# A change to a kernel

A Trainium2 kernel in Tile. Each change is traced through the code before it is run; then its result is given, and at the end why.

## The inputs

From the reference program:

~~~python
D_MODEL = 1024
BATCH = 1
SEQ = 1024
DEPTH = 2
N_A_LAYERS = DEPTH // 2
N_B_LAYERS = DEPTH - N_A_LAYERS
S5_GROUP = 16
S5_GROUPS = D_MODEL // S5_GROUP
S5_STATE = 64
DT_MIN = 0.001
DT_MAX = 0.1
SB_HEADS = 16
SB_HEAD_DIM = D_MODEL // SB_HEADS
Q_BLOCK = 128
D_FF = 4 * D_MODEL
DEEPNORM_ALPHA = (2.0 * DEPTH) ** 0.25
DEEPNORM_BETA = (8.0 * DEPTH) ** -0.25
LN_EPS = 1e-5
kernel_name = "s5_stickbreaking_yoco_deepnorm"
~~~

The reference program's inputs, by name, type and shape:

~~~text
x: float32 [1, 1024, 1024]
s5_w_in: float32 [1, 1024, 1024]
s5_lambda_re: float32 [1, 64, 64]
s5_lambda_im: float32 [1, 64, 64]
s5_b_re: float32 [1, 64, 64, 16]
s5_b_im: float32 [1, 64, 64, 16]
s5_c_re: float32 [1, 64, 16, 64]
s5_c_im: float32 [1, 64, 16, 64]
s5_d: float32 [1, 1024]
s5_log_step: float32 [1, 64]
s5_w_glu: float32 [1, 1024, 1024]
s5_b_glu: float32 [1, 1024]
s5_w_out: float32 [1, 1024, 1024]
sb_w_kv: float32 [1024, 2048]
sb_w_q: float32 [1, 1024, 1024]
sb_w_out: float32 [1, 1024, 1024]
mlp_w1: float32 [2, 1024, 4096]
mlp_b1: float32 [2, 4096]
mlp_w2: float32 [2, 4096, 1024]
mlp_b2: float32 [2, 1024]
ln_mix_g: float32 [2, 1024]
ln_mix_b: float32 [2, 1024]
ln_mlp_g: float32 [2, 1024]
ln_mlp_b: float32 [2, 1024]
~~~

## The kernel

This version passes the check below. Parts that the changes do not touch are left out, as marked.

~~~python
import math
from contextlib import ExitStack
import concourse.bass as bass
import concourse.tile as tile
from concourse import mybir
from concourse.masks import make_identity
from concourse._compat import with_exitstack
F32 = mybir.dt.float32
F32R = mybir.dt.float32r
AF = mybir.ActivationFunctionType
ALU = mybir.AluOpType
PSUM = bass.MemoryType.PSUM
DRAM = bass.MemoryType.DRAM
P = 128
D = 1024
S = 1024
KD = D // P
FF = 4096
NG = 64
NST = 64
GH = 16
T8 = 8
NC = S // T8
HEADS = 16
HD = 64
HF = 512
ALPHA = 4.0 ** 0.25
EPS = 1e-5
LAG = 2
NP = FF // P // 2
CH = 4
TWO_PI = 2.0 * math.pi
# ... lines 33 to 35 left out
MAGIC = 1.5 * 2.0 ** 23
PI_IN = 3.1415925
GELU_C = math.sqrt(2.0 / math.pi)
GELU_A = 0.044715
@with_exitstack
def trunk(ctx, tc, A, out):
    nc = tc.nc
    act, dve, pool, pe, dma = nc.scalar, nc.vector, nc.gpsimd, nc.tensor, nc.sync
    cst = ctx.enter_context(tc.tile_pool(name="cst", bufs=1))
    drp = ctx.enter_context(tc.tile_pool(name="drp", bufs=1, space=DRAM))
    acts = ctx.enter_context(ExitStack())
    actp = acts.enter_context(tc.tile_pool(name="actp", bufs=4))
    def mkpool(st, name, bufs, space=None, side=None):
        kw = {"space": space} if space is not None else {}
        if side:
            kw["side"] = side
        return st.enter_context(tc.tile_pool(name=name, bufs=bufs, reuse_waits="tile", **kw))
    ident = cst.tile([P, P], F32, name="ident")
    make_identity(nc, ident)
    ones = cst.tile([P, 1], F32, name="ones")
    dve.memset(ones, 1.0)
    warm = cst.tile([P, 1], F32, name="warm")
    act.copy(warm, ones)
    nhalf = cst.tile([P, 1], F32, name="nhalf")
    dve.memset(nhalf, -0.5)
    bglu = cst.tile([P, KD], F32, name="bglu")
    b1s = [cst.tile([P, FF // P], F32, name=f"b1_{l}") for l in range(2)]
    def load_biases():
        dma.dma_start(bglu, A["b_glu"])
        for l in range(2):
            dma.dma_start(b1s[l], A["b1"][l])
    x2_d = drp.tile([S, D], F32, name="x2_d")
    x_d = [drp.tile([S, D], F32, name=f"xm{l}_d") for l in range(2)]
    h_d = drp.tile([NP, 7, P, HF], F32, name="h_d")
    v_d = drp.tile([HEADS, KD, P, P], F32R, name="v_d")
    o_d = drp.tile([2, D, S], F32, name="o_d")
    class Act:
        def __init__(self, pl, tag, name):
            self.t = [pl.tile([P, KD // 2, S], F32R, tag=tag, name=f"{name}{q}") for q in range(2)]
        def __getitem__(self, i):
            k = i[1]
            q = (k.start if isinstance(k, slice) else k) // 4
            k = slice(k.start - 4 * q, k.stop - 4 * q) if isinstance(k, slice) else k - 4 * q
            return self.t[q][(i[0], k) + tuple(i[2:])]
    def act_tiles(pl, tag, name):
        return [Act(pl, tag, f"{name}_{x}") for x in "hl"]
    def half(h):
        return slice(h * HF, (h + 1) * HF)
    def tok(t):
        return slice(t * P, (t + 1) * P)
    def dense_fm(ps, w, xa, ks=range(KD), hs=(0, 1)):
        for k in ks:
            wh, wl = w[k]
            for h in hs:
                pe.matmul(ps[h], wh, xa[0][:, k, half(h)], start=(k == 0), stop=False)
            for h in hs:
                pe.matmul(ps[h], wh, xa[1][:, k, half(h)], start=False, stop=False)
            for h in hs:
                pe.matmul(ps[h], wl, xa[0][:, k, half(h)], start=False, stop=(k == KD - 1))
    def dense_tm(ps, xa, t, ws, ks=range(KD)):
        for k in ks:
            wh, wl = ws[k]
            pe.matmul(ps, xa[0][:, k, tok(t)], wh, start=(k == 0), stop=False)
            pe.matmul(ps, xa[0][:, k, tok(t)], wl, start=False, stop=False)
            pe.matmul(ps, xa[1][:, k, tok(t)], wh, start=False, stop=(k == KD - 1))
    def split(hi, lo, src):
        act.copy(hi, src)
        dve.tensor_sub(lo, src, hi)
    def load_w(pl, src, name, cols=D, raw=None, tag="w"):
        out = []
        for c in range(cols // HF):
            t = pl.tile([P, 2, HF], F32R, tag=tag, name=f"w_{name}{c}")
            r = raw
            if r is None:
                r = raws[-1].tile([P, HF], F32, tag="raw", name=f"r_{name}{c}")
                dma.dma_start(r, src[:, c] if len(src.shape) == 3 else src[:, half(c)])
            split(t[:, 0], t[:, 1], r)
            out.append((t[:, 0], t[:, 1]))
        return out
    raws = []
    class Slots:
        def __init__(self, pools):
            self.pools, self.n = pools, 0
        def load(self, src, name):
            return load_w(self.next(), src, name)
        def next(self):
            self.n += 1
            return self.pools[(self.n - 1) % len(self.pools)]
        def of(self, src, name):
            return load_w(self.next(), None, name, HF, src)[0]
    def rows2(w, j, cols):
        return w[2 * j * P:2 * (j + 1) * P, cols].rearrange("(a p) f -> p a f", p=P)
    def flat(ws):
        return sum(ws, [])
    def by_k(w):
        return [tuple(v[:, tok(q)] for v in c) for c in w for q in range(HF // P)]
    def bcast(pl, src, name, tag=None):
        t = pl.tile([P, D], F32, tag=tag or name, name=name)
        dma.dma_start(t, src.to_broadcast([P, D]))
        return t
    class LayerNorm:
        def __init__(self, pl, y, g, b, nm, last=False, dst=None):
            self.pl, self.y, self.g, self.b, self.nm, self.last, self.dst = pl, y, g, b, nm, last, dst
            self.st = pl.tile([P, 2, 6], F32, tag="bnst", name=f"st{nm}", bufs=4)
        def stats(self, *hs):
            for h in hs or (0, 1):
                dve.bn_stats(self.st[:, h], self.y[:, half(h)])
        def center(self):
            pl, y, nm = self.pl, self.y, self.nm
            mv = pl.tile([P, 2], F32, tag="bnmv", name=f"mv{nm}", bufs=4)
            dve.bn_aggr(mv, self.st)
            ve = pl.tile([P, 2], F32, tag="bnve", name=f"ve{nm}", bufs=4)
            dve.tensor_scalar(ve[:, 0:1], mv[:, 1:2], EPS, None, op0=ALU.add)
            dve.tensor_scalar(ve[:, 1:2], mv[:, 0:1], -1.0, None, op0=ALU.mult)
            self.rs = pl.tile([P, 1], F32, tag="bnrs", name=f"rs{nm}", bufs=4)
            pool.tensor_tensor(self.rs, ve[:, 0:1], nhalf, op=ALU.pow)
            for c in self.parts():
                act.activation(y[:, c], y[:, c], AF.Identity, bias=ve[:, 1:2])
        def parts(self):
            return [half(0), half(1)] if self.last else [slice(0, D)]
        def scale(self):
            y = self.y
            for c in self.parts():
                dve.scalar_tensor_tensor(y[:, c], y[:, c], self.rs, self.g[:, c], op0=ALU.mult, op1=ALU.mult)
                dve.tensor_add(y[:, c], y[:, c], self.b[:, c])
                if self.dst is not None:
                    dma.dma_start(self.dst[:, c], y[:, c])
    def transpose(psp, tag, y, kq, nm):
        pt = psp.tile([P, 4, P], F32, tag=tag, name=f"pt{nm}")
        for k in range(4):
            pe.transpose(pt[:, k], y[:, tok(kq * 4 + k)], ident)
        return pt
    def transpose_split(psp, tag, y, t, xa, nm):
        for kq in range(2):
            pt = transpose(psp, tag, y, kq, f"{nm}_{t}{kq}")
            ks = slice(kq * 4, kq * 4 + 4)
            split(xa[0][:, ks, tok(t)], xa[1][:, ks, tok(t)], pt)
    class XOps:
        def __init__(self, pl, nm):
            self.nm, self.t2 = nm, {}
            self.op = {n_: self.two(pl, "act", n_) for n_ in ("B11", "B21", "B22")}
            self.ring = pl.tile([P, 2, 4, HF], F32, tag="act", name=f"{nm}ring")
        def two(self, pl, tag, n_):
            t = pl.tile([P, 2, KD // 2, HF], F32R, tag=tag, name=f"{self.nm}{n_}")
            return t[:, 0], t[:, 1]
        def put(self, psp, tag, n_, src, t):
            pt = psp.tile([P, 4, P], F32, tag=tag, name=f"pt{self.nm}{n_}{t}")
            for k in range(4):
                pe.transpose(pt[:, k], src[:, tok(k)], ident)
            h_, l_ = [v[:, :, tok(t % 4)] for v in self.op[n_]]
            split(h_, l_, pt)
        def first(self, psp, tag, y, t):
            for n_, h in (("B11", 0), ("B21", 1)):
                self.put(psp, tag, n_, y[t][:, half(h)], t)
        def more(self, tp_, tag):
            for n_ in ("T1", "T2", "T3", "T4"):
                self.op[n_] = self.two(tp_, tag, n_)
        def sums(self, y, t):
            a0, a1, b0, b1 = [y[t - 4 * j][:, half(h)] for j in (1, 0) for h in range(2)]
            dve.tensor_sub(a0, a0, b0)
            t2 = self.t2[t] = raws[-1].tile([P, HF], F32, tag="raw", name=f"{self.nm}t2{t}")
            dve.tensor_add(t2, a0, b1)
            dve.tensor_sub(b0, b1, b0)
            dve.tensor_sub(a1, t2, a1)
        def second(self, psp, tag, y, t):
            self.put(psp, tag, "B22", y[t][:, half(1)], t)
        def third(self, psp, tag, y, t):
            self.put(psp, tag, "T1", y[t - 4][:, half(0)], t)
            self.put(psp, tag, "T2", self.t2.pop(t), t)
            self.put(psp, tag, "T3", y[t][:, half(0)], t)
            self.put(psp, tag, "T4", y[t - 4][:, half(1)], t)
    gT = None
    glu, wbs = ExitStack(), ExitStack()
    with ExitStack() as ph:
# ... lines 210 to 215 left out
        NQ = 32
        def small(nm, shape=(P, NQ)):
            return pr.tile(list(shape), F32, tag=nm, name=nm)
        lr, li, ls = small("lr"), small("li"), small("ls")
        x_in = {}
        def load_x(k, h):
            x_in[k, h] = xp.tile([P, HF], F32, tag="xraw", name=f"xr{k}{h}")
            dma.dma_start(x_in[k, h], A["xT"][tok(k), half(h)])
        xs_ = ExitStack()
        xp = mkpool(xs_, "s5x", 6, side="right")
        rws = ExitStack()
        raws.append(mkpool(rws, "s5r", 3, side="right"))
        raw0 = raws[-1].tile([P, HF], F32, tag="raw", name="r_win000")
        dma.dma_start(raw0, A["w_in"][tok(0), half(0)])
        load_x(0, 0)
        for t_, n_ in ((ls, "ls"), (li, "li"), (lr, "lr")):
            dma.dma_start(t_, A[n_])
        load_x(0, 1)
        i32 = sp.tile([32, 32], F32, name="i32")
        dve.tensor_copy(i32, ident[0:32, 0:32])
        dsk = sp.tile([32, NG], F32, name="dsk")
        Dm = [sp.tile([P, 4, P], F32, name=f"Dm{x}") for x in range(1)]
        VTs = [sp.tile([P, 4, T8 + 1, GH], F32, name=f"VT{x}") for x in range(2)]
# ... lines 239 to 247 left out
        pool.tensor_tensor(dt, ec, ls, op=ALU.pow)
# ... lines 249 to 264 left out
        NS = 8
# ... lines 266 to 286 left out
        def cmul(o, a, b, n):
            u, w = t1[:, :n], t2[:, :n]
            dve.tensor_mul(u, a[0], b[0])
            dve.tensor_mul(w, a[1], b[1])
            dve.tensor_sub(o[0], u, w)
            dve.tensor_mul(u, a[0], b[1])
            dve.tensor_mul(w, a[1], b[0])
            dve.tensor_add(o[1], u, w)
        def bcn(x, n):
            return [v.unsqueeze(1).to_broadcast([P, n, NQ]) for v in x]
# ... lines 297 to 325 left out
        X1 = sp.tile([P, 8, 2, NQ], F32, name="X1")
        X2 = sp.tile([P, 8, 2, NQ], F32, name="X2")
        Q1 = sp.tile([P, 9, 2, NQ], F32, name="Q1")
        Q2 = sp.tile([P, 9, 2, NQ], F32, name="Q2")
        M8 = sp.tile([P, 2, NQ], F32, name="M8")
        for dst, srcs in ((X1, (pw[0], pw[1])), (X2, (npwi, pw[0])), (Q1, (pf[0], npfi)), (Q2, (npfi, npfr))):
# ... lines 332 to 334 left out
        TA = [sp.tile([P, 8, NQ], F32, name=f"TA{x}") for x in range(2)]
        TB = [sp.tile([P, 16, NQ], F32, name=f"TB{x}") for x in range(2)]
# ... lines 337 to 344 left out
        u_sb = [up_.tile([P, 32, T8, GH], F32, tag="u", name=f"u{n}") for n in range(2)]
        def load_w_in(n, k, raw=None):
            return load_w(wp, A["w_in"][tok(k), half(n)], f"win{n}{k}", HF, raw)[0]
        def u_mm(ps, w, k, j):
            pe.matmul(ps, xT[0][:, k, tok(j)], w[0], start=(k == 0), stop=False)
            pe.matmul(ps, xT[0][:, k, tok(j)], w[1], start=False, stop=False)
            pe.matmul(ps, xT[1][:, k, tok(j)], w[0], start=False, stop=(k == KD - 1))
        pbs = {}
        def load_bc(n):
            if n not in pbs:
                pbs[n] = sp.tile([P, 4, 4, GH], F32, tag="pb", name=f"pb{n}", bufs=2)
                dma.dma_start(pbs[n], A["s5bc"][n])
        def u_out(n, j, ps):
            act.copy(u_sb[n][:, :, j], ps.rearrange("p (g h) -> p g h", h=GH))
        with ExitStack() as ph2:
            psa = mkpool(ph2, "psa", 8, PSUM)
            ps = [psa.tile([P, HF], F32, tag="u", name=f"pa{j}") for j in range(T8)]
# ... lines 362 to 385 left out
        def outer_tables(i):
# ... lines 387 to 390 left out
            cc = tp.tile(sh, F32, tag="cc", name=f"cc{i}", bufs=1)
            sc = tp.tile(sh, F32, tag="sc", name=f"sc{i}", bufs=1)
            x1 = tp.tile(sh, F32, tag="ox", name=f"ox1{i}", bufs=1)
            x2 = tp.tile(sh, F32, tag="tv", name=f"ox2{i}", bufs=1)
# ... lines 395 to 402 left out
            for hh in range(2):
                r = slice(hh * 64, hh * 64 + 64)
                pair = []
                for tag, src in (("C", cc), ("S", sc)):
                    t_ = tp.tile([P, 4, NC], F32, tag=tag, name=f"{tag}{i}{hh}", bufs=2)
# ... lines 408 to 412 left out
        class Half:
            def __init__(self, n):
                self.n, self.i, self.hh = n, n // 2, n % 2
                self.nm = f"_{n}"
                self.qs = slice(self.i * 4, self.i * 4 + 4)
                self.g0 = 4 * n
            def t(self, tag, shape=(P, 4, NC), bufs=1):
                return tp.tile(list(shape), F32, tag=tag, name=f"{tag}{self.nm}", bufs=bufs)
            def coef(self, tabs, m):
                sh = [P, 4, m, GH]
                return [v[:, 0:m, self.hh, self.qs].rearrange("p m q -> p q m") for v in tabs], sh
            def v_pre(self):
                xx, sh = self.coef((X1, X2), T8)
                self.xx = [v[:, :, ::-1].unsqueeze(3).to_broadcast(sh) for v in xx]
                self.bb = [pbs[self.n][:, x].unsqueeze(2).to_broadcast(sh) for x in (0, 1)]
                self.tv = self.t("tv", sh)
                pool.tensor_mul(self.tv, self.xx[1], self.bb[1])
            def w_pre(self):
                qq, sh = self.coef((Q1, Q2), 9)
                self.qq = [v.unsqueeze(3).to_broadcast(sh) for v in qq]
                self.cc = [pbs[self.n][:, x].unsqueeze(2).to_broadcast(sh) for x in (2, 3)]
                self.tw = self.t("tw", sh)
                pool.tensor_mul(self.tw, self.qq[1], self.cc[1])
            def v_coef(self):
                self.VT = VTs[self.hh]
                v = self.VT[:, :, 0:T8]
                dve.tensor_mul(v, self.xx[0], self.bb[0])
                dve.tensor_add(v, v, self.tv)
            def v_trans(self):
                pv = ps1.tile([P, 4, P], F32, tag="pv", name=f"pv{self.nm}")
                for q in range(4):
                    pe.transpose(pv[:, q], self.VT[:, q, 0:T8].rearrange("p j h -> p (j h)"), ident)
                self.V, self.Vs = self.t("V"), self.t("Vs")
                act.copy(self.V, pv)
                act.copy(self.Vs[:, :, 0:64], pv[:, :, 64:128])
                act.mul(self.Vs[:, :, 64:128], pv[:, :, 0:64], -1.0)
            def w_coef(self):
                WW = self.WW = self.t("WW", (P, 4, 9, GH), 2)
                dve.tensor_mul(WW, self.qq[0], self.cc[0])
                dve.tensor_add(WW, WW, self.tw)
            def skip(self):
                self.di = self.t("di", (32, 4, 32))
                pool.tensor_mul(self.di, i32.unsqueeze(1).to_broadcast([32, 4, 32]),
                                dsk[:, self.g0:self.g0 + 4].unsqueeze(2).to_broadcast([32, 4, 32]))
            def kern(self):
                pk = ps1.tile([32, 4, P], F32, tag="pv", name=f"pk{self.nm}")
                VT, WW = self.VT, self.WW
# ... lines 460 to 471 left out
            def u_trans(self):
                pu = ps1.tile([P, 4, P], F32, tag="pv", name=f"pU{self.nm}")
                for q in range(4):
                    pe.transpose(pu[:, q], u_sb[self.n // 8][:, (self.g0 + q) % 32].rearrange("p j h -> p (j h)"), ident)
                self.U = self.t("U", bufs=2)
                act.copy(self.U, pu)
            def into(self):
                p1 = ps1.tile([P, 4, NC], F32, tag="p12", name=f"p1{self.nm}")
                p2 = ps1.tile([P, 4, NC], F32, tag="p12", name=f"p2{self.nm}")
# ... lines 481 to 485 left out
                R = self.R = self.t("R")
# ... lines 487 to 490 left out
            def scan(self):
                R = self.R
                c = 4 * self.i
                for q in range(4):
                    dve.tensor_tensor_scan(out=R[:, q], data0=M8[:, self.hh, c + q:c + q + 1].to_broadcast([P, NC]),
                                           data1=R[:, q], initial=0.0, op0=ALU.mult, op1=ALU.add)
                self.Rc = self.t("Rc")
                self.Rs = tp.tile([P, 4, NC], F32, tag="v2", name=f"Rs{self.nm}")
                pool.memset(self.Rc[:, :, 0:1], 0.0)
                pool.memset(self.Rs[:, :, 0:1], 0.0)
                pool.tensor_mul(self.Rs[:, :, 1:], R[:, :, 0:NC - 1], self.S[:, :, 0:NC - 1])
                dve.tensor_mul(self.Rc[:, :, 1:], R[:, :, 0:NC - 1], self.C[:, :, 0:NC - 1])
            def y_mm(self):
                py = self.py = ps1.tile([P, T8, 4, GH], F32, tag="py", name=f"py{self.nm}")
                for q in range(4):
                    pe.matmul(py[:, :, q], self.U[:, q], self.D[:, q], start=True, stop=False)
                    pe.matmul(py[:, :, q], self.Rc[:, q], self.WW[:, q, 1:9].rearrange("p m h -> p (m h)"),
                              start=False, stop=False)
                    pe.matmul(py[:, :, q], self.Rs[:, q], self.W2[:, q].rearrange("p m h -> p (m h)"),
                              start=False, stop=True)
                s_ = self.s = self.t("gs", (P, T8, 4, GH))
                act.activation(s_, py, AF.Square)
            def gelu1(self):
                dve.scalar_tensor_tensor(self.s, self.s, 1.0 / GELU_A, self.py, op0=ALU.add, op1=ALU.mult)
                act.activation(self.s, self.s, AF.Tanh, scale=GELU_C * GELU_A)
            def gelu2(self):
                if self.hh == 0:
                    zts[self.i] = self.t("zt", (P, T8, 8, GH), bufs=3)
                f = lambda v: v.rearrange("p j q h -> p j (q h)")
                dve.scalar_tensor_tensor(f(zts[self.i][:, :, 4 * self.hh:4 * self.hh + 4]), f(self.s), 1.0, f(self.py),
                                         op0=ALU.add, op1=ALU.mult)
        def z_out(i):
            for jq in range(2):
                pz = psu.tile([P, 4, NC], F32, tag="u", name=f"pz{i}{jq}")
                for j in range(4):
                    pe.transpose(pz[:, j], zts[i][:, jq * 4 + j].rearrange("p g h -> p (g h)"), ident)
                hi, lo = [v[:, i, half(jq)].rearrange("p (j c) -> p j c", j=4) for v in gT]
                act.mul(hi, pz, 0.5)
                dve.scalar_tensor_tensor(lo, pz, 0.5, hi, op0=ALU.mult, op1=ALU.subtract)
        def stage_b(js):
            for j in js:
                ps = psu.tile([P, HF], F32, tag="u", name=f"pb{j}")
                for k in range(KD):
                    u_mm(ps, w_b[k], k, j)
                    yield
                u_out(1, j, ps)
        wg, pg = {}, {}
        def glu_w(f):
            wg[f] = by_k(wsl.load(A["w_glu"][f], f"glu{f}"))
        def glu_ps(f):
            pl, tag = ((ps1, "p12"), (ps1, "pv"), (ps1, "py"), (psu, "u"))[f % 4]
            pg[f] = [pl.tile([P, HF], F32, tag=tag, name=f"pg{f}{h}") for h in range(2)]
        def glu_ahead():
            for f in range(2):
                glu_ps(f)
                for k in range(KD - 1):
                    dense_fm(pg[f], wg[f], gT, [k])
                    yield
        tabs, zts = {}, {}
        NH = 2 * KD
        NE = 6
        GS = (6, 1, 1, 1, 0), (3, 2, 0, 0, 0)
        FS = (2,1,1,1,1)
        H = [Half(n) for n in range(NH)]
# ... lines 555 to 558 left out
        for n in range(-3, NH + 1):
# ... lines 560 to 563 left out
            def fill(i):
                if n < NE:
                    for _ in range(FS[i]):
                        next(bunits, None)
                elif n >= NH - 1:
                    for _ in range(GS[n - NH + 1][i]):
                        next(gunits, None)
# ... lines 571 to 611 left out
            if n >= NE:
                if zwait:
                    z_out(zwait.pop(0))
            if cur:
                cur.gelu2()
# ... lines 617 to 620 left out
    def proj_ln(ph, wk, load1, xa, xo, xd, y_load, g_src, b_src, nm, y_tiles, ahead, pre={}, kd=0):
        cp = mkpool(ph, f"{nm}c", 1)
# ... lines 623 to 627 left out
        late, nxt, lns = [], [], {}
        def add(t, py, n):
            ys = y_tiles[t][:, half(n)]
            dve.scalar_tensor_tensor(ys, ys, ALPHA, py, op0=ALU.mult, op1=ALU.add)
        def norm(t):
            lns[t] = LayerNorm(cp, y_tiles[t], g, b, f"{nm}{t}", t == 7, xd[tok(t)])
            lns[t].stats()
            lns[t].center()
        def trans():
            if late:
                t = late.pop(0)
                xo.first(pst, "t", y_tiles, t)
        for n in range(2):
            for ts in (range(4), range(4, 8)) if n == 0 else (range(4), (4, 5), (6, 7)):
                pys = {t: pre[t] if n == 0 and t in pre else psy.tile([P, HF], F32, tag="y", name=f"{nm}py{n}{t}")
                       for t in ts}
                if n == 0 or ts[0]:
                    for j in range(KD // 2):
                        for t in ts:
                            k0 = kd if n == 0 and t in pre else 0
                            dense_tm(pys[t], xa, t, wk, range(max(k0, 2 * j), 2 * j + 2))
                        if ts[0] and n == 0:
                            nxt += load1(j)
                        if n == 1:
# ... lines 652 to 659 left out
                    for t in ts if n else ():
                        norm(t)
                    if n and ts[0] == 4:
                        for t in ts:
                            lns[t].scale()
                else:
                    for t in ts:
                        dense_tm(pys[t], xa, t, wk)
                        add(t, pys[t], n)
                        norm(t)
                        lns[t].scale()
                        late.append(t)
                        if len(late) > LAG:
                            trans()
            wk = nxt
        return [lns[t].scale for t in (6, 7)]
    PROD = ("M1", "M5", "M6", "M3", "M7", "M2", "M4")
    XOP = {"M1": "B11", "M5": "T1", "M6": "T2", "M3": "B22", "M7": "T3", "M2": "B21", "M4": "T4"}
    def w1_src(l, p, i, j):
        return A["w1"][l, 2 * p + i][:, half(j)]
    def mlp_up(l, xo, y_tiles, w1, nm, ypool, tpool, tag, wb, uside, rest, down):
# ... lines 681 to 684 left out
        def bank(p, m):
            c = "A" if m in ("M1", "M6", "M7", "M4") else "C" if m in ("M5", "M3") else "B"
            if (p, c) not in banks:
                banks[p, c] = (psA if c == "A" else psX).tile([P, HF], F32, tag="p", name=f"{nm}{c}{p}")
            return banks[p, c]
        def prod(p, m, w):
            ps_, (xh, xl) = bank(p, m), xo.op[XOP[m]]
            first = m in ("M1", "M5", "M2")
            for k, (wh, wl) in enumerate(by_k([w])):
                pe.matmul(ps_, wh, xh[:, k], start=first and k == 0, stop=False, skip_group_check=True)
                pe.matmul(ps_, wh, xl[:, k], start=False, stop=False, skip_group_check=True)
                pe.matmul(ps_, wl, xh[:, k], start=False, stop=k == 3, skip_group_check=True)
        xo.more(tpool, tag)
        raw, sums, tmp, hs = {}, {}, {}, {}
        IJ = ((0, 0), (0, 1), (1, 0), (1, 1))
        def load_raw(p):
            for q, (i, j) in enumerate(IJ):
                raw[p, i, j] = xo.ring[:, p % 2, q]
                dma.dma_start(raw[p, i, j], w1_src(l, p, i, j))
        load_raw(0)
        load_raw(1)
        EA = 4
        kp = []
        def early(q):
            p, m = q // 2, "M1" if q % 2 == 0 else "M2"
            prod(p, m, w1[q])
            if m == "M2":
                if not p % 2:
                    kp.append(wb.tile([P, 2, HF], F32, tag="w", name=f"{nm}kM2{p}"))
                tmp[p, m] = kp[-1][:, p % 2]
                act.copy(tmp[p, m], bank(p, m))
        def w_early(q, pl):
            w1.append(load_w(pl, w1_src(l, q // 2, 0, q % 2), f"{nm}1_{q}", HF)[0])
        early(0)
        xo.third(psX, "p", y_tiles, 4)
        rest[0]()
        w_early(4, wb)
        w_early(5, wb)
        early(1)
        rest[1]()
        xo.third(psX, "p", y_tiles, 5)
        early(2)
        w_early(6, wa)
        early(3)
        w_early(7, wa)
        xo.sums(y_tiles, 6)
        xo.second(psX, "p", y_tiles, 6)
        early(4)
        xo.sums(y_tiles, 7)
        xo.third(psX, "p", y_tiles, 6)
        early(5)
        early(6)
        xo.second(psX, "p", y_tiles, 7)
        xo.third(psX, "p", y_tiles, 7)
        early(7)
        ypool.close()
        down.room()
# ... lines 742 to 745 left out
        def operand(p, m):
# ... lines 747 to 749 left out
            else:
                src = raws[-1].tile([P, HF], F32, tag="raw", name=f"{nm}s{m}{p}")
                if m == "M5":
                    dve.tensor_add(src, r(2, 1), r(2, 2))
                elif m == "M6":
                    dve.scalar_tensor_tensor(src, sums[p, "M5"], -1.0, r(1, 1), op0=ALU.mult, op1=ALU.subtract)
                elif m == "M3":
                    dve.tensor_sub(src, r(1, 2), sums[p, "M6"])
# ... lines 758 to 761 left out
        def keep(p, m):
            t = tmp[p, m] = mp.tile([P, HF], F32, tag="m", name=f"{nm}k{m}{p}")
            act.copy(t, bank(p, m))
        def finish(p, n_, src, sign, i):
            h = hs[p, n_]
            act.activation(h, src, AF.Relu, bias=b1s[l][:, 2 * p + i:2 * p + i + 1], scale=sign)
            act.activation(h, h, AF.Square)
        def h_new(p, n_):
            hs[p, n_] = hp.tile([P, HF], F32, tag="h", name=f"{nm}h{n_}{p}")
            return hs[p, n_]
        def store(p, n_, q):
            pool.dma_start(h_d[p, q], hs[p, n_])
        def add(p, n_, a, b, op=ALU.add):
            dve.tensor_tensor(h_new(p, n_), a, b, op=op)
# ... lines 776 to 786 left out
                def s1():
                    add(p, "s1", hs[p, "A21"], hs[p, "A22"])
                    store(p, "s1", 1)
# ... lines 790 to 798 left out
                def s23():
                    h_new(p, "s2")
                    dve.scalar_tensor_tensor(hs[p, "s2"], hs[p, "s1"], -1.0, hs[p, "A11"], op0=ALU.mult,
                                             op1=ALU.subtract)
                    store(p, "s2", 2)
                    add(p, "s3", hs[p, "A11"], hs[p, "A21"])
                    store(p, "s3", 4)
                def s4():
                    add(p, "s4", hs[p, "A12"], hs[p, "s2"], ALU.subtract)
                    store(p, "s4", 3)
# ... lines 809 to 814 left out
        LA = 2
        NSTEPS = len(steps)
# ... lines 817 to 846 left out
    class Down:
        HQ = {"M1": 0, "M5": 1, "M6": 2, "M3": 3, "M7": 4, "M2": 5, "M4": 6}
        ORDER = ("M1", "M2", "M5", "M6", "M3", "M7", "M4")
        PARTS = ((0, 0), (1, 0), (0, 1), (1, 1))
        def __init__(self, l, nm, xd, wb, last, then=None):
            self.l, self.nm, self.xd, self.wb, self.last, self.then = l, nm, xd, wb, last, then
            self.sl = Slots([wa] * 4 + [wb] * 4)
            self.raw, self.hraw, self.ready = {}, {}, {}
            self.st = ExitStack()
            self.units = [(c, m, p) for c in range(NP // CH) for m in self.ORDER for p in range(c * CH, (c + 1) * CH)]
        def room(self):
            self.pf = mkpool(self.st, f"{self.nm}pf", 4, side="right")
            b2 = mkpool(self.st, f"{self.nm}b", 1, side="right")
            self.b2 = bcast(b2, A["b2"][self.l], f"{self.nm}b2")
        def tile(self, pl, nm_, tag):
            return pl.tile([P, HF], F32, tag=tag, name=f"{self.nm}{nm_}")
        def ahead(self, i, n, ring):
            q, r = divmod(i - 12, 5)
            if 0 <= q < 16:
                xs = self.xd[tok(q // 2), half(q % 2)]
                if r == 0:
                    self.yt = self.tile(self.pf, f"ya{q}", "p")
# ... lines 869 to 886 left out
        def load_raw(self, p, parts, pl=None, to=None):
            for i, n in parts:
                t = to if to is not None else self.tile(pl or self.wr2, f"r{p}{i}{n}", "p" if pl else f"r{i}{n}")
                self.raw[p, i, n] = t
                dma.dma_start(t, A["w2"][self.l, 2 * p + i][:, half(n)])
        def load_h(self, p, m, pl=None, to=None):
            t = self.hraw[p, m] = to if to is not None else self.tile(pl or self.hr, f"h{m}{p}", "p" if pl else "h")
            dma.dma_start(t, h_d[p, self.HQ[m]])
        def prep_h(self, p, m):
            return self.sl.of(self.hraw.pop((p, m)), f"{self.nm}H{m}{p}")
        def prep_w(self, p, m):
            r = lambda i, j: self.raw[p, i - 1, j - 1]
# ... lines 899 to 909 left out
        def bank(self, m, t):
            return self.banks["C" if m in ("M5", "M3", "M2") else "A"][t]
        def unit(self, p, m, ops, ts, first, last):
            (hh, hl), (wh, wl) = ops
            for t in ts:
                ps_ = self.bank(m, t)
                pe.matmul(ps_, hh[:, tok(t)], wh, start=first, stop=False, skip_group_check=True)
                pe.matmul(ps_, hh[:, tok(t)], wl, start=False, stop=False, skip_group_check=True)
                pe.matmul(ps_, hl[:, tok(t)], wh, start=False, stop=last, skip_group_check=True)
        def evict(self, m, t):
            a, n, op = {"M1": (0, 0, ALU.add), "M5": (4, 1, ALU.subtract), "M6": (0, 1, ALU.add),
                        "M3": (0, 1, ALU.add), "M7": (4, 1, ALU.subtract), "M2": (0, 0, ALU.add),
                        "M4": (4, 0, ALU.subtract)}[m]
            ys = self.y[a + t][:, half(n)]
            dve.tensor_tensor(ys, ys, self.bank(m, t), op=op)
        def load_y(self, a, n):
            for t in range(a, a + 4):
                dma.dma_start(self.y[t][:, half(n)], self.xd[tok(t), half(n)])
        def run(self, ph):
            nm, l, then = self.nm, self.l, self.then
            yp = mkpool(ph, f"{nm}y", 8)
            cp = mkpool(ph, f"{nm}c", 1)
            self.hr = mkpool(ph, f"{nm}hr", 3)
            psC = mkpool(ph, f"{nm}pc", 4, PSUM)
            psA = mkpool(ph, f"{nm}pa", 4, PSUM)
            wst = ExitStack()
            self.wr2 = mkpool(wst, f"{nm}wr", CH + 1)
            self.y = [yp.tile([P, D], F32, tag="y", name=f"{nm}y{t}") for t in range(8)]
# ... lines 938 to 940 left out
            later = [lambda: [self.load_raw(p, self.PARTS[2:3]) for p in range(CH)], lambda: self.load_y(4, 1),
                     lambda: [self.load_raw(p, self.PARTS[3:4]) for p in range(CH)], lambda: self.load_y(0, 1),
                     lambda: self.load_y(4, 0)]
            lns, queue, tail = {}, [], []
            gb = []
            def ln(t):
                lns[t] = LayerNorm(cp, self.y[t], gb[0], gb[1], f"{nm}{t}", t == 7, (out if self.last else x2_d)[tok(t)])
            def ln_a(t):
                if t not in lns:
                    ln(t)
                    lns[t].stats()
                lns[t].center()
            def ls(t):
                lns[t].scale()
            def trans(t):
                if then:
                    transpose_split(psC, "p", self.y[t], t, xn, nm)
            LA = 3
            LH = 2
            N = len(units)
            TP = 3
            for i in range(-LA, N):
                if 0 <= i + LA + LH < N and i + LA + LH > CH:
                    self.load_h(units[i + LA + LH][2], units[i + LA + LH][1])
                end = i >= 0 and units[i][2] % CH == CH - 1
                hw = []
                if i + LA < N:
                    c, m, p = units[i + LA]
                    if (p, m) not in ready:
                        hw.append(self.prep_h(p, m))
                        if not end:
                            hw.append(self.prep_w(p, m))
                            ready[p, m] = hw
                    if m == "M4" and c + 1 < NP // CH and not end:
                        self.load_raw(p + CH, self.PARTS)
                elif then and i + LA == N:
                    wst.close()
                    then.begin(ph)
                if then and i + LA >= N:
                    for _ in range(2):
                        then.load(0, then.wv)
# ... lines 982 to 984 left out
                q, fin = p % CH, c == NP // CH - 1
                if i % 2 == 0 and later:
                    later.pop(0)()
                if q == 0 and m in ("M1", "M5", "M2"):
                    pl = psC if m in ("M5", "M2") else psA
                    bk = [pl.tile([P, HF], F32, tag="p", name=f"{nm}{m}{c}{t}") for t in range(4)]
                    if m == "M1":
                        self.banks = {"A": bk}
                    else:
                        self.banks["C"] = bk
                first = q == 0 and m in ("M1", "M5", "M2")
                lst = q == CH - 1
                if fin and m == "M3" and q == 0:
                    gb = [bcast(cp, A[f"lnf{x}"][l], f"{nm}{x}") for x in "gb"]
                if fin and m == "M7" and q == 0:
                    xn = act_tiles(actp, "act", f"{nm}xo") if then else None
                    if then:
                        queue = [[(ln_a, 0)], [(ls, 0)], [(ln_a, 1), (trans, 0)], [(ls, 1)], [(trans, 1)]]
                    else:
                        queue = [[(ln_a, 0)], [(ln_a, 1), (ls, 0)], [(ln_a, 2), (ls, 1)], [(ln_a, 3), (ls, 2)],
                                 [(ls, 3)]]
                if fin and m == "M4" and q >= CH - TP:
                    tail.append((p, m, ready.pop((p, m)), first, lst))
                    if q < CH - 1:
                        continue
                    for t in range(4):
# ... lines 1011 to 1013 left out
                        if then:
                            continue
                        lns[4 + t].stats(0)
                        lns[4 + t].center()
                        if t:
                            lns[3 + t].scale()
                    if not then:
                        lns[7].scale()
                    continue
                self.unit(p, m, ready.pop((p, m)), range(4), first, lst)
                if end:
                    self.evict(m, 0)
                    self.evict(m, 1)
                    if hw:
                        c, m_, p = units[i + LA]
                        hw.append(self.prep_w(p, m_))
                        ready[p, m_] = hw
                        if m_ == "M4" and c + 1 < NP // CH:
                            self.load_raw(p + CH, self.PARTS)
                    self.evict(m, 2)
                    self.evict(m, 3)
                for f, a in queue.pop(0) if queue else ():
                    f(a)
                if fin and m == "M7" and q == CH - 1:
                    for t in range(2 if then else 4, 8):
                        ln(t)
                        if not then:
                            lns[t].stats(1)
            if then:
                for k in range(KD):
                    then.load(0, then.wv)
                then.xa = xn
                then.run(psA, trans, lns, self.sl)
            else:
                wst.close()
            self.st.close()
            return xn
    def w1_ahead(l, w1):
        def one(j):
            w1.append(load_w(wa, w1_src(l, j // 2, 0, j % 2), f"m{l}1_{j}", HF)[0])
        return one
    class VProject:
        def begin(self, ph):
            self.vp = mkpool(ph, "vp", 3)
            self.wv = mkpool(ph, "vw", KD)
            self.ws = [[], []]
        def load(self, n, pl):
            k = len(self.ws[n])
            if k == KD:
                return
            r = raws[-1].tile([P, HF], F32, tag="raw", name=f"r_v{n}{k}")
            dma.dma_start(r, A["w_kv"][tok(k), D + n * HF:D + (n + 1) * HF])
            t = pl.tile([P, 2, HF], F32R, tag="w", name=f"w_v{n}{k}")
            split(t[:, 0], t[:, 1], r)
            self.ws[n].append((t[:, 0], t[:, 1]))
        def out(self, n, t, pv):
            vt = self.vp.tile([P, S], F32R, tag="vt", name=f"vt{n}{t}").rearrange("p (h e) -> p h e", e=P)
            split(vt[:, :, 0:HD], vt[:, :, HD:], pv.rearrange("p (h d) -> p h d", d=HD))
            pool.dma_start(v_d[n * 8:(n + 1) * 8, t].rearrange("h s e -> s h e"), vt)
        def run(self, psA, trans, lns, sl):
            def mm(n, t):
                pv = psA.tile([P, HF], F32, tag="p", name=f"pv{n}{t}")
                dense_tm(pv, self.xa, t, self.ws[n])
                self.out(n, t, pv)
            for t in (2, 3):
                lns[t].stats()
                lns[t].center()
            for t in (2, 3):
                lns[t].scale()
            for t in range(8):
                mm(0, t)
                if t < 4:
                    lns[4 + t].stats()
                    lns[4 + t].center()
                if t < 6:
                    if t > 1:
# ... lines 1090 to 1096 left out
    with ExitStack() as ph:
        with ExitStack() as ph1:
# ... lines 1099 to 1102 left out
            y_tiles = [yp.tile([P, D], F32, tag="y", name=f"y0_{t}") for t in range(8)]
            with ExitStack() as ph2:
                zp = mkpool(ph2, "gz", 2)
                def glu_out(f, ps):
                    for h in range(2):
                        z = zp.tile([P, HF], F32, tag="z", name=f"zg{f}{h}")
                        pool.tensor_add(z, gT[0][:, f, half(h)], gT[1][:, f, half(h)])
                        gt = zp.tile([P, HF], F32, tag="gt", name=f"gt{f}{h}")
                        act.activation(gt, ps[h], AF.Sigmoid, bias=bglu[:, f:f + 1])
                        dve.tensor_mul(gt, gt, z)
                        src = gt.rearrange("p (j c) -> p j c", j=4)
                        hv, lv = [v[:, f].rearrange("p (c j) -> p j c", j=8)[:, 4 * h:4 * h + 4] for v in gg]
                        split(hv, lv, src)
                wo = []
                def ahead(i):
                    if i < KD:
                        glu_w(i)
                    else:
                        wo.append(wsl.load(rows2(A["w_out"], i - KD, half(0)), f"so0{i - KD}"))
# ... lines 1122 to 1133 left out
            def y_load(t):
                dma.dma_start(y_tiles[t], A["x"][tok(t)])
# ... lines 1136 to 1150 left out
    PT = range(2)
    def load_so(j, n):
        w = A["sb_out"]
        if j < 2:
            return load_w(wa, rows2(w, j, half(n)), f"ao{n}{j}")
        return [load_w(qt, w[tok(k), half(n)], f"ao{n}{k}", HF, tag=f"{'kq'[k // 2 % 2]}{'hl'[k % 2]}")[0]
                for k in (2 * j, 2 * j + 1)]
    with ExitStack() as ph:
# ... lines 1159 to 1165 left out
        def load_p(nm, p):
            return by_k(load_w(wa, A[f"w_{nm}"][p], f"{nm}{p}"))
        def project_all():
            seq = [(nm, p) for p in range(KD) for nm in "kq"]
            nxt = vpr.wk0
            for i, (nm, p) in enumerate(seq):
# ... lines 1172 to 1174 left out
                hi, lo = hl = [qt.tile([P, S], F32R, tag=f"{nm}{y}", name=f"{nm}{y}{p}") for y in "hl"]
                for h in range(2):
                    ps = psj.tile([P, HF], F32, tag="j", name=f"pj{nm}{p}{h}")
# ... lines 1178 to 1185 left out
        def stack(p, x):
            r = slice(x * 64, x * 64 + 64)
            out = {}
            for nm, parts in (("kh", "hh"), ("kl", "ll"), ("q", "hl")):
                t_ = qp.tile([P, S], F32R, tag=f"{nm}s{x}", name=f"{nm}s{p}{x}")
                for b_ in range(2):
                    pool.dma_start(t_[b_ * 64:b_ * 64 + 64], prs[p][nm[0]]["hl".index(parts[b_])][r])
                out[nm] = t_
            heads[2 * p + x] = out
        class Step:
            def __init__(self, n):
                self.p, self.x, self.t = n // 16, n // 8 % 2, n % 8
                self.h = n // 8
                self.ns = (self.t + 1) * P
                self.nm = f"{self.h}_{self.t}"
            def scores(self):
                if self.t == 0:
                    self.v = ap_.tile([P, KD, P], F32R, tag="v", name=f"v{self.h}", bufs=2)
# ... lines 1204 to 1208 left out
                be = self.be = ap_.tile([P, S], F32, tag="be", name=f"be{self.nm}", bufs=3)
                qq = self.qq = ap_.tile([P, S], F32, tag="qq", name=f"qq{self.nm}", bufs=3)
                for s0 in range(0, ns, HF):
                    s1 = min(ns, s0 + HF)
                    pz = pss.tile([P, HF], F32, tag="z", name=f"pz{self.nm}{s0}")[:, :s1 - s0]
# ... lines 1214 to 1220 left out
            def weights(self):
                ns, be, qq = self.ns, self.be, self.qq
                rev = qq[:, 0:ns][:, ::-1]
                dve.tensor_tensor_scan(out=rev, data0=rev, data1=rev, initial=1.0, op0=ALU.mult, op1=ALU.bypass)
                dve.tensor_mul(be[:, 0:ns - 1], be[:, 0:ns - 1], qq[:, 1:ns])
            def trans(self):
                t, e = self.t, self.t % 2
                if e == 0:
                    self.w = [tw.tile([P, KD, 2, P], F32R, tag=f"wT{y}", name=f"wT{y}{self.nm}") for y in "hl"]
                else:
                    self.w = ST[8 * self.h + t - 1].w
                for s0 in range(0, t + 1, 4):
                    nb = min(4, t + 1 - s0)
                    pt = pst.tile([P, 4, P], F32, tag="t", name=f"pt{self.nm}{s0}")
                    for b_ in range(nb):
                        pe.transpose(pt[:, b_], self.be[:, tok(s0 + b_)], ident)
                    split(*[w_[:, s0:s0 + nb, e] for w_ in self.w], pt[:, :nb])
            def out(self):
                tp_, v = self.t // 2, self.v
                wh, wl = self.w
                po = pso.tile([P, 2, P], F32, tag="o", name=f"po{self.nm}")
# ... lines 1242 to 1248 left out
                ob = tw.tile([P, 2 * P], F32, tag="ob", name=f"ob{self.nm}")
# ... lines 1250 to 1255 left out
        UN = 4 * KD + 1
        for _ in range(UN):
            next(units)
        NSTEP = 8 * HEADS
        ST = [Step(n) for n in range(NSTEP)]
        UE = 6
# ... lines 1262 to 1270 left out
        def load_o(k, h):
            z, z2 = [raws[-1].tile([P, HF], F32, tag="raw", name=f"ol{k}{h}{b_}") for b_ in range(2)]
            for b_, z_ in enumerate((z, z2)):
                dma.dma_start(z_, o_d[b_, tok(k), half(h)])
            dve.tensor_add(z, z, z2)
            split(oT[0][:, k, half(h)], oT[1][:, k, half(h)], z)
        def out_ahead():
            for t in PT:
                pre[t] = psj.tile([P, HF], F32, tag="j", name=f"aopy0{t}")
# ... lines 1280 to 1309 left out
    with ExitStack() as ph:
# ... lines 1311 to 1313 left out
        with ExitStack() as ph2:
# ... lines 1315 to 1319 left out
            y_tiles = [yp.tile([P, D], F32, tag="y", name=f"y2_{t}") for t in range(8)]
            def y_load2(t):
                dma.dma_start(y_tiles[t], x2_d[tok(t)])
# ... lines 1323 to 1335 left out
def _layout(inp):
# ... lines 1337 to 1344 left out
    def fm(w):
        n = w.shape[1] // P
        return c(w.reshape(KD, P, n, P).transpose(2, 1, 0, 3).reshape(n, P, KD * P))
# ... lines 1348 to 1361 left out
    def compact(a):
        return c(a.reshape(KD, 2, 4, NST).transpose(1, 3, 0, 2).reshape(P, 32))
# ... lines 1364 to 1366 left out
    r["d"] = c(np.tile(f["s5_d"][0].reshape(NG, GH).T, (2, 1)))
# ... lines 1368 to 1373 left out
def kernel(**inputs):
# ... lines 1375 to 1380 left out
    for k, a in arrays.items():
        feed[f"in_{k}"] = a
        aps[k] = nc.dram_tensor(f"in_{k}", a.shape, mybir.dt.from_np(a.dtype), kind="ExternalInput").ap()
    out = nc.dram_tensor("out_0", (S, D), F32, kind="ExternalOutput").ap()
# ... lines 1385 to 1389 left out
~~~

## The check

Each version is built for the chip and then run in the instruction-level simulator with its race detector on. The run must end, and the outputs must be finite and agree with the reference within bounds. A version can fail by a data race, a semaphore race, a deadlock, NaN or inf, wrong values, a read of memory that it has not written, or a refusal by the build. The simulator fills memory that was never written with NaN and refuses most reads of bytes that still belong to an earlier tile. Tile gives a tile its slot at its first write; tiles of one tag take their slots in the order in which the code first writes them, while other ready work may be reordered; a deadlock over slots is found when the kernel is built. The race detector takes semaphore waits and drains, with what follows from them, as order. Queue order serves between TensorE's matmuls and transposes, except in the row-tile case below; on another engine it does not order a compute instruction's write after an earlier compute instruction's read, whatever the distance. It also counts as data races, when nothing orders them, two engines on one PSUM bank and 32-partition quadrant, reads included; two matmuls from different row tiles of one tiling mode into one bank and quadrant; and two Pool instructions in which different Q7 cores both read or both write the same 16 partitions, the cores being counted from each operand's start partition. A wait on an engine's compute instruction covers its earlier compute instructions. Most reads of SBUF or PSUM bytes last written under another tensor's name are refused, padding included.

## Change 1, to the kernel above

~~~diff
--- before.py
+++ after.py
@@ -134,8 +134,9 @@
         dma.dma_start(t, src.to_broadcast([P, D]))
         return t
     class LayerNorm:
-        def __init__(self, pl, y, g, b, nm, last=False, dst=None):
+        def __init__(self, pl, y, g, b, nm, last=False, dst=None, gp=None):
             self.pl, self.y, self.g, self.b, self.nm, self.last, self.dst = pl, y, g, b, nm, last, dst
+            self.gp = gp
             self.st = pl.tile([P, 2, 6], F32, tag="bnst", name=f"st{nm}", bufs=4)
         def stats(self, *hs):
             for h in hs or (0, 1):
@@ -155,7 +156,16 @@
             return [half(0), half(1)] if self.last else [slice(0, D)]
         def scale(self):
             y = self.y
-            for c in self.parts():
+            for h in range(2) if self.gp else ():
+                c = half(h)
+                dve.scalar_tensor_tensor(y[:, c], y[:, c], self.rs, self.gp[h], op0=ALU.mult, op1=ALU.mult)
+                if self.last:
+                    dve.tensor_add(y[:, c], y[:, c], self.b[:, c])
+                    dma.dma_start(self.dst[:, c], y[:, c])
+            if self.gp and not self.last:
+                pool.tensor_add(y, y, self.b)
+                dma.dma_start(self.dst, y)
+            for c in self.parts() if not self.gp else ():
                 dve.scalar_tensor_tensor(y[:, c], y[:, c], self.rs, self.g[:, c], op0=ALU.mult, op1=ALU.mult)
                 dve.tensor_add(y[:, c], y[:, c], self.b[:, c])
                 if self.dst is not None:
@@ -942,9 +952,10 @@
                      lambda: [self.load_raw(p, self.PARTS[3:4]) for p in range(CH)], lambda: self.load_y(0, 1),
                      lambda: self.load_y(4, 0)]
             lns, queue, tail = {}, [], []
-            gb = []
+            gb, gp = [], None
             def ln(t):
-                lns[t] = LayerNorm(cp, self.y[t], gb[0], gb[1], f"{nm}{t}", t == 7, (out if self.last else x2_d)[tok(t)])
+                lns[t] = LayerNorm(cp, self.y[t], gb[0], gb[1], f"{nm}{t}", t == 7,
+                                   (out if self.last else x2_d)[tok(t)], gp)
             def ln_a(t):
                 if t not in lns:
                     ln(t)
@@ -1001,7 +1012,10 @@
                     if then:
                         queue = [[(ln_a, 0)], [(ls, 0)], [(ln_a, 1), (trans, 0)], [(ls, 1)], [(trans, 1)]]
                     else:
-                        queue = [[(ln_a, 0)], [(ln_a, 1), (ls, 0)], [(ln_a, 2), (ls, 1)], [(ln_a, 3), (ls, 2)],
+                        gp = [psC.tile([P, HF], F32, tag="p", name=f"{nm}g{h}") for h in range(2)]
+                        for h in range(2):
+                            act.copy(gp[h], gb[0][:, half(h)])
+                        queue = [[(ln_a, 0)], [(ls, 0)], [(ln_a, 1)], [(ls, 1)], [(ln_a, 2)], [(ls, 2)], [(ln_a, 3)],
                                  [(ls, 3)]]
                 if fin and m == "M4" and q >= CH - TP:
                     tail.append((p, m, ready.pop((p, m)), first, lst))
@@ -1015,6 +1029,8 @@
                             continue
                         lns[4 + t].stats(0)
                         lns[4 + t].center()
+                        for f, a in queue.pop(0) if queue else ():
+                            f(a)
                         if t:
                             lns[3 + t].scale()
                     if not then:
~~~

### Trace

1. The diff, hunk by hunk.
 - `LayerNorm.__init__` gains `gp=None`, stored as `self.gp`. The `st` tile (tag `bnst`, `bufs=4`) is unchanged.
 - `scale` gains a path for non-empty `gp`. Two DVE half multiplies take gamma from `gp[h]`. Then, for the last token tile, there is a DVE add and a DMA per half; for the others, one full-width Pool add and one DMA. The old loop is skipped.
 - `Down.run`: `gp` starts as None, and `ln` passes it.
 - `Down.run`, M7 of the last chunk without `then`: two `psC` tiles of tag `p`, two ACT copies from `gb[0]`, and a queue of 8 single entries in place of 5 entries.
 - Tail of M4: one `queue.pop(0)` per trip of `for t in range(4)`, after `lns[4 + t].center()`.

2. Python semantics. `for c in self.parts() if not self.gp else ()` iterates a conditional expression, so exactly one path runs. `gp` is a local of `run` that the closure `ln` reads at call time. It is assigned at M7 q=0 before the first `ln_a` of that trip is popped. With `then` set it stays None and the old path runs. These close.

3. PSUM slots: do the two `gp` tiles find room? `psC` has 4 bufs of one 2 KiB bank each. In the last chunk `ORDER` gives M1, M2, M5, M6, M3, M7, M4. `psC` tiles are created at M2 and at M5; M3 reuses the M5 banks. M3's last trip runs `evict(m, 0)` to `evict(m, 3)`, the last reads of those banks. M7 and M4 use bank set "A". The gamma tiles therefore reuse slots whose last readers come earlier, and nothing after them takes a `psC` slot without `then`. That closes.

4. Operands of the new instructions. ACT writes fp32 to PSUM, which is a 4-byte dtype. The DVE multiply has `y` and `rs` in SBUF and only `gp[h]` in PSUM, within the limit of one PSUM tensor input that the Trainium skill's PSUM page states. The Pool add touches only SBUF (`y`, `self.b`), all starting at partition 0, so each Q7 core stays on its own 16 partitions. `gb[0]` is loaded at M3 q=0, ahead of the copy. ACT writing a gamma bank and DVE reading it touch the same tile, so Tile orders them; TensorE is then in the `psA` banks. Bounds: `y` is [128, 1024] and `self.dst` is `out[tok(t)]`, the same shape. These close.

5. Queue trips by hand. CH = 4, TP = 3, NP = 16, so the last chunk is c = 3, p = 12..15, q = 0..3.
 - M7 q=0 pops (ln_a, 0).
 - M7 q=1 pops (ls, 0).
 - M7 q=2 pops (ln_a, 1).
 - M7 q=3 pops (ls, 1). The same trip then runs `for t in range(2 if then else 4, 8): ln(t)` with `lns[t].stats(1)` for t = 4, 5, 6, 7.
 - M4 q=0 is below `CH - TP` = 1, so it reaches the pop and takes (ln_a, 2).
 - M4 q=1 and q=2 `continue`.
 - M4 q=3 runs the tail: t=0 does `center` of tile 4, then (ls, 2); t=1 does `center` of 5, then (ln_a, 3); t=2 does `center` of 6, then (ls, 3); t=3 finds the queue empty.
 All eight entries are consumed, so no normalization is lost.

6. Did the order of the LayerNorms move relative to the `bnst` slots? Before, the pops at M7 q=0..3 ran ln_a for 0, 1, 2, 3, so all four early tiles had passed `dve.bn_aggr(mv, self.st)` before tiles 4..7 were written. The 4 slots then passed from st0..st3 to st4..st7. Now only 0 and 1 have been centred at that point. First writes under `bnst` in code order become st0, st1, st4, st5, st6, st7, st2, st3.

7. Slot run for `bnst` (4 slots):
 - st0 and st1 take two slots; each has its last read in its own `bn_aggr` at M7 q=0 and q=2.
 - st4 and st5 take the two unused slots.
 - st6 and st7 take those of st0 and st1.
 - st2, first written by `lns[t].stats()` in ln_a(2) at M4 q=0, needs one of st4..st7 to be released.
 Tile st4 still has `lns[4 + t].stats(0)` and the `bn_aggr` in `center` to come, both in the tail of M4. The same holds for st5..st7. So st2 must wait for a tail instruction that the code writes after it.

8. Can reordering rescue it by running `center` of tile 4 early, while st2 waits? That `center` begins with `dve.bn_aggr(mv, self.st)` into a new `mv` of tag `bnmv`. First writes of one tag follow code order: mv0, mv1, mv2 (M4 q=0), then mv4 (tail). So the first write of mv4 comes after that of mv2. The write of mv2 reads st2, st2 waits for a slot of st4..st7, and the earliest release is st4's, after the `bn_aggr` that writes mv4. The cycle is mv4 after mv2, mv2 after st2, st2 after the release of st4, and that release after mv4's write. Releasing st5, st6 or st7 needs mv5, mv6 or mv7, later still in the same tag. No schedule breaks it.

9. Could left-out lines close the gap? The tail's omitted lines precede `if then: continue` and are not shown. The printed `lns[4 + t].stats(0)` and `lns[4 + t].center()` still use st4..st7 after them, and the printed ln_a(2) at M4 q=0 still comes before. The failing branch is the one without `then`, which is the default of `Down.__init__`.

10. Remaining places. `bnrs` and `bnve` have 4 slots too. At most tiles 2, 3 and a few tail tiles are live, and each `ls` follows closely, so they add nothing ahead of the cycle. Space grows by no SBUF tile.

11. Weighing. The gamma in PSUM, the Pool add and the queue count all hold. The stretched queue puts the statistics of tiles 2 and 3 behind those of 4..7, which already hold all four `bnst` slots until the tail. The cycle through `bnst` and `bnmv` is certain on every schedule and is met while the kernel is built. The forecast is a deadlock over slots.

Verdict before the run: it deadlocks (chance of passing: 4 in 100).

### Result

The version deadlocked.

~~~text
DeadlockException: Deadlock detected!
Tile std12_21913 (needed by I-21914, InstBNStats from kernel.py::143) is waiting for a slot of tag 'bnst' of pool 'd1c' (bufs=4); all of that tag's slots are held by std14_21886, std15_21888, std16_21890, std17_21892.
If the tiles on a line above must be live at the same time, raise bufs= for their tag or give some of them another tag.
  line 1401, in kernel: with tile.TileContext(nc) as tc:
~~~

## Trying a fix

Steps 6 to 8 of the trace found it: `std12_21913` is st2, needed by the BNStats I-21914 of `ln_a(2)`. The four `bnst` slots of `d1c` are held by st4 to st7, `std14_21886` to `std17_21892`. A fifth slot keeps the stretched queue and early statistics, and is needed only where `gp` is set.

~~~diff
--- before.py
+++ after.py
@@ -138,5 +138,5 @@
             self.pl, self.y, self.g, self.b, self.nm, self.last, self.dst = pl, y, g, b, nm, last, dst
             self.gp = gp
-            self.st = pl.tile([P, 2, 6], F32, tag="bnst", name=f"st{nm}", bufs=4)
+            self.st = pl.tile([P, 2, 6], F32, tag="bnst", name=f"st{nm}", bufs=5 if gp else 4)
         def stats(self, *hs):
             for h in hs or (0, 1):
~~~

With five slots, st2 takes the one that st0 or st1 leaves, beside st4 to st7. Its `bn_aggr` then frees it for st3, and mv2 is written before mv4, so the cycle is gone. Every LayerNorm of `d1c` sees the same `gp`, hence one count per tag. The live `bnrs` tiles stay within four. The main risk is space: 48 bytes per partition before padding, beside left-out pools. A small miss there seems unlikely. Chance of passing: 91 in 100.

The patched version passed the check.

The run confirms that a fifth `bnst` slot lets the build finish, and that the left-out pools leave room for it; the patched version was not run on a chip. The patch cures the fault for the check: the order over slots can now be met, and no wait was added by hand. It gives up one small SBUF slot in the pool and nothing of the change. The printed lines show no other place to mend.

## Why change 1 failed

The deciding rules are in the check's text: a tile takes its slot at its first write, and tiles of one tag are first written in code order. Before the change, the queue ran `ln_a` for 0 to 3 by the last M7 trip, ahead of the `ln(t)` and `lns[t].stats(1)` of tiles 4 to 7. The four early statistics tiles were therefore finished before the late ones needed their slots.

On a chip. The build stops while the instructions are being ordered, so no program exists and nothing reaches a chip.

The trace in hindsight. The cause reached is the real one. Steps 5 to 8 decided it and hold: the hand run of the pops, the order of first writes under `bnst` and the `bnmv` cycle. Step 9 notes left-out tail lines and does not rest on them; the message settles that they do not free a slot in time.

To carry over. When a work queue is stretched so that some tiles of a tag are first written later, list the first writes in code order against the slots, and check that no holder is released only by an instruction that must follow the waiting tile.
